# A change to a kernel

A Trainium2 kernel in raw Bass. Each change is traced through the code before it is run; then its result is given, and at the end why.

## The inputs

From the reference program:

~~~python
D_MODEL = 1024
BATCH = 1
SEQ = 256
DEPTH = 1
DEC_BATCH = 8
DEC_SEQ = 4
PAST_LEN = 2048
PAGE_SIZE = 128
HG_HEADS = 8
HG_DK = 128
HG_DV = 128
HG_DIM = HG_HEADS * HG_DK
HG_CHUNK = 32
SSD_EXPAND = 2
SSD_INNER = SSD_EXPAND * D_MODEL
SSD_HEADDIM = 64
SSD_HEADS = SSD_INNER // SSD_HEADDIM
SSD_GROUPS = 4
SSD_HPG = SSD_HEADS // SSD_GROUPS
SSD_STATE = 128
CONV_K = 4
CONV_DIM = SSD_INNER + 2 * SSD_GROUPS * SSD_STATE
SSD_CHUNK = 64
N_EXPERTS = 32
TOP_K = 4
D_FF = D_MODEL
SWIGLU_LIMIT = 7.0
SWIGLU_ALPHA = 1.702
MOE_BLOCK = 128
ALPHA = (2.0 * DEPTH) ** 0.25
BETA = (8.0 * DEPTH) ** -0.25
LN_EPS = 1e-5
RMS_EPS = 1e-6
IN_SPLITS = (HG_DIM, HG_DIM, HG_DIM, HG_DIM, SSD_INNER, CONV_DIM, SSD_HEADS, D_MODEL, D_MODEL)
N_IN = sum(IN_SPLITS)
kernel_name = 'hgrn2_mamba2_moe_deepnorm_step'
~~~

The reference program's inputs, by name, type and shape:

~~~text
x_prompt: float32 [1, 256, 1024]
x_sample: float32 [8, 4, 1024]
state_hgrn: float32 [1, 8, 8, 128, 128]
state_ssm: float32 [1, 8, 32, 64, 128]
state_conv: float32 [1, 8, 3, 3072]
hg_lower_bounds: float32 [1, 1024]
w_in: float32 [1, 1024, 11296]
hg_norm_w: float32 [1, 1024]
hg_proj: float32 [1, 1024, 1024]
conv_w: float32 [1, 4, 3072]
conv_b: float32 [1, 3072]
dt_bias: float32 [1, 32]
a_log: float32 [1, 32]
d_skip: float32 [1, 32]
ssd_norm_w: float32 [1, 2048]
ssd_proj: float32 [1, 2048, 1024]
w_out: float32 [1, 1024, 1024]
ln1_g: float32 [1, 1024]
ln1_b: float32 [1, 1024]
router_w: float32 [1, 1024, 32]
router_b: float32 [1, 32]
w_gu: float32 [1, 32, 1024, 2048]
b_gu: float32 [1, 32, 2048]
w_down: float32 [1, 32, 1024, 1024]
b_down: float32 [1, 32, 1024]
ln2_g: float32 [1, 1024]
ln2_b: float32 [1, 1024]
~~~

## The kernel

This version passes the check below. Parts that the changes do not touch are left out, as marked.

~~~python
import math
from contextlib import ExitStack, contextmanager
import concourse.bass as bass
from concourse import mybir
F32 = mybir.dt.float32
BF16 = mybir.dt.bfloat16
I32 = mybir.dt.int32
U32 = mybir.dt.uint32
ALU = mybir.AluOpType
ACT = mybir.ActivationFunctionType
AX_X = mybir.AxisListType.X
P = 128
# ... lines 13 to 40 left out
CW = 512
# ... lines 42 to 66 left out
def build(nc, x_prompt, x_sample, state_hgrn, state_ssm, state_conv, hg_lower_bounds, w_in, hg_norm_w, hg_proj,
# ... lines 68 to 82 left out
    with ctx:
        ps = ctx.enter_context(nc.psum_tensor("ps", [P, 8, 512], F32))
        ident = at("ident", 96, [P, P])
        tri = at("tri", 96.5, [P, P])
        ones = at("ones", 97, [P, P])
# ... lines 88 to 102 left out
        ring = [at(f"ring{i}", 16 * i, [P, KD, CW]) for i in range(2)]
# ... lines 104 to 111 left out
        def chunk_src(c):
            return w_k[:, :, bass.ds(c, CW)]
# ... lines 114 to 156 left out
        dstep, astep, pstep = Steps(S("dve_step")), Steps(S("act_step")), Steps(S("pool_step"))
        stored = 0
        with nc.Block() as block:
            @block.sync
            def _(sp):
                x_s = x_sample.rearrange("b s d -> (b s) d")
                sp.dma_start(xtok[:, 0, 0:CW], x_prompt[0, 0:P, 0:CW]).then_inc(s_in[0], 16)
                sp.dma_start(xtok[0:32, 2, 0:CW], x_s[:, 0:CW]).then_inc(s_in[0], 16)
                for i in range(4):
                    if i == 1:
                        for t in range(2):
                            sp.dma_start(xtok[:, t, CW:D], x_prompt[0, P * t:P * t + P, CW:D]).then_inc(s_in[1], 16)
                        sp.dma_start(xtok[0:32, 2, CW:D], x_s[:, CW:D]).then_inc(s_in[1], 16)
                    sp.dma_start(ring[0][:, 2 * i:2 * i + 2, :], w_k[:, 2 * i:2 * i + 2, C_X:C_X + CW]).then_inc(s_first[i] if i < 3 else s_w[0], 16)
                sp.dma_start(ring[1][:], chunk_src(C_X + CW)).then_inc(s_w[1], 16)
                with sp.Fori(1, 3) as i:
                    for n in range(2):
                        sp.wait_ge(s_mt, i * 8 + (4 * n - 4))
                        sp.dma_start(ring[n][:], chunk_src(i * (2 * CW) + (C_X + n * CW))).then_inc(s_w[n], 16)
                for n in range(2):
                    sp.wait_ge(s_mt, CT - 4 + 4 * n)
                    sp.dma_start(ring[n][:], chunk_src(C_F + n * CW)).then_inc(s_w[n], 16)
# ... lines 179 to 184 left out
            def _(pool):
                g = nc.gpsimd
                pstep.on(pool)
                g.memset(ones[:], 1.0).then_inc(s_ones, 1)
# ... lines 189 to 191 left out
                for band in (slice(0, 32), slice(32, 64), slice(64, 96), slice(96, 128)):
# ... lines 193 to 204 left out
                pstep(g.affine_select(out=tri[:], in_=ones[:], compare_op=ALU.is_ge, fill=0.0, base=0,
                                pattern=[[1, P]], channel_multiplier=-1))
                for r in range(4):
                    pstep(g.affine_select(out=cmask[32 * r:32 * r + 32, :], in_=ones[32 * r:32 * r + 32, 0:CH],
# ... lines 209 to 222 left out
                g.tensor_tensor(smask[:], sbatch[:], tri[0:32, 0:32], ALU.mult).then_inc(s_const, 1)
            @block.scalar
            def _(act):
                a = nc.scalar
                vr = vrows[0]
                act.dma_start(xtok[:, 1, 0:CW], x_prompt[0, P:2 * P, 0:CW]).then_inc(s_in[0], 16)
# ... lines 229 to 307 left out
            def _(pe):
                m = nc.tensor
                pe.wait_ge(s_ones, 1)
                for _ in range(12):
                    m.matmul(ps[:, 7, 0:P], ones[:], ones[:], start=True, stop=True)
# ... lines 313 to 449 left out
        q_dta = S("dta_ready")
# ... lines 451 to 535 left out
        m_p, m_g = S("block_tokens_selected"), S("block_gates_selected")
        m_x, m_xs, m_xt, m_xc = S("block_gathered"), S("block_copied"), S("block_transposed"), S("block_transposed_copied")
        m_u = S("gate_up_ready")
        m_sg, m_a = S("gate_sigmoid_ready"), S("activation_ready")
# ... lines 540 to 542 left out
        m_op = S("accumulators_opened")
# ... lines 544 to 604 left out
        xs = at("xs", 104, [P, CW])
        xe = at("xe", 106, [P, 4, 2, BLK])
        aT = at("aT", 108, [P, 4, 2, BLK])
        up = at("up", 110, [P, CW])
        sg = at("sg", 112, [P, CW])
        ysb = [at(f"ysb{i}", kb, [P, CW]) for i, kb in enumerate((96.5, 102))]
        yq = at("yq", 101, [P, 256])
# ... lines 612 to 624 left out
        lnq = at("lnq", 80, [P, 4, CW])
# ... lines 626 to 632 left out
        ACC, B_YS = (0, 1, 4, 6), 7
# ... lines 634 to 650 left out
        bands = [slice(32 * i, 32 * i + 32) for i in range(4)]
        def group(n):
            return n % 2, n // 2
        with nc.Block() as block:
            @block.sync
            def _(sp):
# ... lines 657 to 660 left out
                def chunk(c):
                    src = (C_Z + (c - 2) * CW if c < 6 else C_Q + (c - 6) * CW if c < 8 else C_V + (c - 8) * CW if c < 12
                           else C_GA + (c - 12) * CW)
# ... lines 664 to 731 left out
                for n in range(2):
                    sp.wait_ge(g_s, 6 + 2 * n)
                    sp.dma_start(ring[n][:], hg_proj[0].rearrange("(k p) n -> p k n", p=P)[:, :, CW * n:CW * n + CW]).then_inc(s_w[n], 16)
                for i in range(2, 4):
                    piece(0, i, i, m_w[i])
                for n in range(2):
                    sp.wait_ge(g_h, 4 + 4 * n)
                    sp.dma_start(ring[n][:], w_out[0].rearrange("(k p) n -> p k n", p=P)[:, :, CW * n:CW * n + CW]).then_inc(s_w[n], 16)
# ... lines 740 to 781 left out
                for n in range(5):
# ... lines 783 to 787 left out
                    cols = slice(CW * h, CW * h + CW)
# ... lines 789 to 791 left out
            def _(pool):
# ... lines 793 to 798 left out
                for q in range(SG):
                    scores = cbm[:, q, 32:T].rearrange("p (c t) -> p c t", c=2)
                    g.tensor_tensor(scores, scores, tri[:].unsqueeze(1).broadcast_to([P, 2, P]), ALU.mult).then_inc(q_neg, 1)
# ... lines 802 to 830 left out
                pstep(g.tensor_copy(trib[:], tri[:]))
                pstep(g.tensor_copy(onesb[:], ones[:]))
                pstep(g.iota(j64[:], [[BLK, 5]], base=0, channel_multiplier=0, allow_small_or_imprecise_dtypes=True))
                pstep(g.tensor_copy(tri3[:], tri[0:32, 0:32].unsqueeze(1).broadcast_to([32, 3, 32])))
# ... lines 835 to 862 left out
            def _(act):
                a = nc.scalar
                astep.on(act)
                def evacuate(i):
# ... lines 867 to 874 left out
                    elif i < I_G:
                        n, t = divmod(i - I_V, 3)
                        last = a.copy(vtok[:, t, CW * n:CW * n + CW] if t < 2 else vts[:, n, :], ps[:, b, :] if t < 2 else ps[:, b, 0:P])
                    elif i < I_GA:
                        n, t = divmod(i - I_G, 3)
                        last = a.activation(gtok[:, t, CW * n:CW * n + CW] if t < 2 else gts[:, n, :], ps[:, b, :] if t < 2 else ps[:, b, 0:P], ACT.Sigmoid)
# ... lines 881 to 1055 left out
                def normal(j, t):
# ... lines 1057 to 1059 left out
                    outs = (slice(0, P),) if rows == P else (bands[2], bands[1], bands[0])
# ... lines 1061 to 1109 left out
                def run(b, odd):
                    act.wait_ge(m_u, b + 1)
                    a.activation(sg[:], ps[:, B_G, :], ACT.Sigmoid, scale=SALPHA).then_inc(m_sg, 1)
# ... lines 1113 to 1125 left out
                    half = slice(BLK, 2 * BLK) if odd else slice(0, BLK)
                    for h in range(2):
                        a.copy(ysb[h][half, :], ps[BLK * h:BLK * h + BLK, B_Y, :]).then_inc(m_yc, 1)
# ... lines 1129 to 1137 left out
                def summed(n):
                    act.wait_ge(f_s, n + 2)
                    a.activation(lnq[:, n - 2, :], ps[:, ACC[n], :], ACT.Copy, scale=-1.0 / D, accum_out=fsum[:, n:n + 1]).then_inc(f_v, 1)
                act.wait_ge(f_s, 3)
                a.activation(junkq[:, 0, :], ps[:, B_YS, 0:256], ACT.Copy, accum_out=fsum[:, 4:5]).then_inc(f_v, 1)
# ... lines 1143 to 1147 left out
                a.activation(junkq[:, 1, :], ps[:, B_YS, 0:256], ACT.Square, bias=mu2[:, 2:3], accum_out=fsq[:, 2:3]).then_inc(f_v, 1)
# ... lines 1149 to 1152 left out
                for n in (2, 3):
                    a.activation(lnq[:, n, :], ps[:, ACC[n], :], ACT.Square, bias=mu2[:, 1:2], accum_out=fsq[:, n + 1:n + 2]).then_inc(f_v, 1)
# ... lines 1155 to 1157 left out
            def _(dve):
# ... lines 1159 to 1164 left out
                v.scalar_tensor_tensor(dta[:], dtv[:], -1.0, alog[:].unsqueeze(1).broadcast_to([P, 3, SH]),
                                       ALU.mult, ALU.mult).then_inc(q_dta, 1)
                dve.wait_ge(q_dta, 1)
# ... lines 1168 to 1315 left out
                for i in range(NPAIR + 5):
# ... lines 1317 to 1352 left out
                    if i in (9, 10):
                        part = slice(0, HH // 2) if i == 9 else slice(HH // 2, HH)
# ... lines 1355 to 1383 left out
                def chain(n):
                    half, t = group(n)
                    heads = slice(4 * half, 4 * half + 4)
# ... lines 1387 to 1399 left out
                def gated(n):
                    half, t = group(n)
                    cols = slice(512 * half, 512 * half + 512)
# ... lines 1403 to 1458 left out
                def pieces(rows):
                    if rows == P:
                        return ((slice(0, P), slice(0, CW), slice(0, CW)),)
                    return tuple((bands[r], slice(0, P), slice(P * r, P * r + P)) for r in range(4))
                def evict(j):
# ... lines 1464 to 1466 left out
                    for pr, pc, cols in pieces(rows):
                        x = xres[0:rows, t, CW * n:CW * n + CW][:, cols]
# ... lines 1469 to 1471 left out
                    dstep(v.bn_stats(bst[0:rows, t, n, :], xres[0:rows, t, CW * n:CW * n + CW]))
# ... lines 1473 to 1477 left out
                def scales(j, t):
                    rows = TILES[t][1]
                    one = slice(t, t + 1)
# ... lines 1481 to 1484 left out
                    dstep(v.scalar_tensor_tensor(lgo[0:rows, t, :], gvec[0:rows, :], nmr[0:rows, one], bvec[0:rows, :], ALU.mult, ALU.add))
                def chosen(t):
                    rows = TILES[t][1]
                    dstep(v.tensor_tensor(eg[0:rows], ecol[0:rows, :].unsqueeze(1).broadcast_to([rows, TOPK, E_]),
                                          id4[0:rows, t, :].unsqueeze(2).broadcast_to([rows, TOPK, E_]), ALU.is_equal))
                def choose(j, t, b):
                    rows = TILES[t][1]
                    dve.wait_ge(t_lg, j + 1)
                    dstep(v.scalar_tensor_tensor(lg[0:rows, t, :], ps[0:rows, b, 0:E_], var[0:rows, t:t + 1], lgo[0:rows, t, :], ALU.mult, ALU.add))
                    dstep(v.max(mx8[0:rows, t, :], lg[0:rows, t, :]))
                    dstep(v.max_index(ix8[0:rows, t, :], mx8[0:rows, t, :], lg[0:rows, t, :]))
                    dstep(v.tensor_copy(id4[0:rows, t, :], ix8[0:rows, t, 0:TOPK]))
                    chosen(t)
                    v.tensor_reduce(msk[0:rows, t, :], eg[0:rows].rearrange("p k e -> p e k"), AX_X, ALU.max).then_inc(t_mk, 1)
                def first_tokens(t):
                    rows, bank, c = ((P, 3, 0), (P, 7, 32), (96, 6, E_))[t]
                    dstep(v.tensor_tensor(dsel[0:rows, t:t + 1], ps[0:rows, bank, c:c + 1], msk[0:rows, t, 0:1], ALU.mult))
                    last = v.tensor_tensor(psel[0:rows, t, :], jcol1[0:rows, :], dsel[0:rows, t:t + 1].broadcast_to([rows, BLK]), ALU.is_equal)
                    if t == 2:
                        dstep(last)
                        last = v.tensor_copy(pselb[:], psel[0:96, 2, :])
                    last.then_inc(m_p, 1)
                def sample_residual(c):
                    cols = slice(256 * c, 256 * c + 256)
                    y = yq[bands[c], :]
                    dstep(v.tensor_tensor(y, xres[0:32, 2, cols], w5[0:32, 256 * c + 256:256 * c + 512], ALU.mult))
                    dstep(v.scalar_tensor_tensor(y, lnb[bands[c], cols], ALPHA, y, ALU.mult, ALU.add))
                both = (slice(0, CW), slice(CW, D))
                dve.wait_ge(g_xr, 48)
                evict(0)
                evict(1)
                evict(2)
                variance(2)
                scales(0, 2)
                evict(3)
                variance(0)
                scales(1, 0)
                dve.wait_ge(t_h, 1)
                for c in range(4):
                    sample_residual(c)
                evict(4)
                choose(0, 2, 2)
                choose(1, 0, 3)
                dve.wait_ge(t_c2, 1)
                dstep(v.tensor_copy(msk[0:96, 2, :], ps[0:96, 6, 0:E_]))
                first_tokens(2)
                evict(5)
                variance(1)
                dve.wait_ge(t_c2, 2)
                first_tokens(0)
                scales(2, 1)
                choose(2, 1, 2)
                v.memset(boff[:], 1.0)
                dstep(v.memset(blocks[:, 0:1], 0.0))
                dve.wait_ge(t_cm, 1)
                first_tokens(1)
                dstep(v.tensor_tensor(nb5[:], ps[:, 7, 96:128].unsqueeze(2).broadcast_to([P, E_, 5]), j64[:].unsqueeze(1).broadcast_to([P, E_, 5]), ALU.is_gt))
                dstep(v.memset(nb5[:, 0, 0:1], 1.0))
                dstep(v.tensor_tensor_scan(blocks[:, 1:1 + 5 * E_], ones[:, 0:1].broadcast_to([P, 5 * E_]), nb5[:].rearrange("p e j -> p (e j)"), 0.0,
                                           ALU.mult, ALU.add))
                before = blocks[:, 0:5 * E_].rearrange("p (e j) -> p e j", j=5)[:, :, 0]
                through = blocks[:, 1:1 + 5 * E_].rearrange("p (e j) -> p e j", j=5)[:, :, 4]
                dstep(v.tensor_scalar(lg[:, 0, :], through, prow[:, 0:1], None, ALU.is_le))
                v.tensor_reduce(ebc[:], lg[:, 0, :], AX_X, ALU.add).then_inc(t_eb, 1)
                dve.wait_ge(m_x, 2)
                v.tensor_copy(xs[:, 256:CW], ps[:, B_XB, 0:256]).then_inc(t_x0, 1)
                h, i, bank = QUARTERS[0]
                dve.wait_ge(m_xt, 1)
                for k in range(2):
                    c = P * k + BLK * h
                    last = v.tensor_scalar(xe[:, 2 * i + k, h, :], ps[:, bank, c:c + BLK], lnT2[:, k, 2 * h + i:2 * h + i + 1],
                                           lnT2[:, k, 4 + 2 * h + i:5 + 2 * h + i], ALU.mult, ALU.add)
                last.then_inc(t_x0, 1)
                dve.wait_ge(t_tb, 1)
                v.tensor_scalar(tab[0:1, 0:64], ps[0:1, B_EB, 0:64], float(E_ - 1), None, ALU.min).then_inc(t_tab, 1)
                v.tensor_scalar(tab[0:1, TAB_N:TAB_N + 1], blocks[0:1, 5 * E_:5 * E_ + 1], -1.0, None, ALU.add).then_inc(t_tab, 1)
                v.tensor_tensor(tab[0:1, TAB_F:TAB_F + 1], ps[0:1, B_EB, 1:2], ecol[0:1, 1:2], ALU.not_equal).then_inc(t_tab, 1)
                dstep(v.scalar_tensor_tensor(dest[:], before.unsqueeze(1).broadcast_to([P, 3, E_]), float(BLK),
                                             ps[:, 7, 0:96].rearrange("p (t e) -> p t e", e=E_), ALU.mult, ALU.add))
                dstep(v.tensor_tensor(dest[:], dest[:], msk[:], ALU.mult))
# ... lines 1565 to 1573 stand in the diff
                                          ALU.is_equal))
                    v.tensor_copy(pselb[:], psel[0:96, 2, :]).then_inc(m_p, 1)
                def run(b, odd, start=None):
                    e = expert(dve, b)
                    dve.wait_ge(m_p, b + 3)
                    if start != 0:
                        dve.wait_ge(m_f, b * 6 - 1)
                    if not odd:
                        dstep(v.memset(gsel[:, :, 1, :], 0.0))
                    v.tensor_tensor(gsel[:, :, 1 if odd else 0, :], psel[:], gm[:, :, bass.ds(e, 1)].broadcast_to([P, 3, BLK]), ALU.mult).then_inc(m_g, 1)
                    v.tensor_copy(esel[:], id3[:, bass.ds(e, 1)].broadcast_to([96, BLK])).then_inc(m_g, 1)
                    dstep(v.tensor_scalar(boff[:], boff[:], float(BLK), None, ALU.add))
# ... lines 1586 to 1603 stand in the diff
                dve.wait_ge(t_ex, 1)
                dstep(v.tensor_reduce(gsum[:], gt4[:], AX_X, ALU.add))
                dstep(v.reciprocal(gsum[:], gsum[:]))
                dstep(v.tensor_tensor(gt4[:], gt4[:], gsum[:].unsqueeze(2).broadcast_to([P, 3, TOPK]), ALU.mult))
                for t, (_, rows) in enumerate(TILES):
                    chosen(t)
                    dstep(v.tensor_tensor(eg[0:rows], eg[0:rows], gt4[0:rows, t, :].unsqueeze(2).broadcast_to([rows, TOPK, E_]), ALU.mult))
                    last = v.tensor_reduce(gm[0:rows, t, :], eg[0:rows].rearrange("p k e -> p e k"), AX_X, ALU.add)
                    dstep(last) if t < 2 else last.then_inc(t_ex, 1)
                dve.wait_ge(t_ex, 2)
                dve.wait_ge(t_w, 2)
                run(0, False, 0)
                run(1, True, 1)
                with turns(dve, 0, TURNS, (dstep, 33)) as it:
                    six(dve, it, end - 1, lambda it, r: run(it * 6 + (r + 2), r % 2 == 1))
                lstep.on(dve)
                def weigh2(n):
                    if n >= 2:
                        dve.wait_ge(f_v, n + 3)
                    t, cols = n // 2, both[n % 2]
                    return v.scalar_tensor_tensor(yout[t][:, cols], ps[:, ACC[n], :], mu2[:, t:t + 1], lnw2[:, cols], ALU.add, ALU.mult)
                def inverse(j, t):
                    dve.wait_ge(f_q, j + 1)
                    lstep(v.reciprocal(fvar[:, t:t + 1], fvar[:, t:t + 1]))
                def normal2(t):
                    for cols in both:
                        v.scalar_tensor_tensor(yout[t][:, cols], yout[t][:, cols], fvar[:, t:t + 1], lnb2[:, cols], ALU.mult, ALU.add).then_inc(f_y, 1)
                for n in range(2):
                    dve.wait_ge(f_s, n + 1)
                    lstep(v.bn_stats(bst2[:, n, :], ps[:, ACC[n], :]))
                lstep(v.bn_aggr(mv2[:], bst2[:]))
                v.tensor_scalar(fvar[:, 0:1], mv2[:, 1:2], LN_EPS, None, ALU.add).then_inc(f_r, 1)
                lstep(v.tensor_scalar(mu2[:, 0:1], mv2[:, 0:1], -1.0, None, ALU.mult))
                dve.wait_ge(g_ln, 16 * 12)
                weigh2(0)
                lstep(weigh2(1))
                inverse(0, 0)
                normal2(0)
                dve.wait_ge(f_v, 3)
                lstep(v.scalar_tensor_tensor(yqo[:], ps[:, B_YS, 0:256], mu2[:, 2:3], lnw4[:], ALU.add, ALU.mult))
                dve.wait_ge(f_m, 2)
                v.tensor_scalar(fvar[:, 2:3], ps[:, B_Y, 1:2], -1.0, LN_EPS, ALU.mult, ALU.add).then_inc(f_r, 1)
                dve.wait_ge(f_c, 1)
                weigh2(2)
                inverse(1, 2)
                v.scalar_tensor_tensor(yqo[:], yqo[:], fvar[:, 2:3], lnb4[:], ALU.mult, ALU.add).then_inc(f_y, 1)
                dve.wait_ge(f_v, 6)
                lstep(v.tensor_tensor(fvar[:, 1:2], fsq[:, 3:4], fsq[:, 4:5], ALU.add))
                v.tensor_scalar(fvar[:, 1:2], fvar[:, 1:2], 1.0 / D, LN_EPS, ALU.mult, ALU.add).then_inc(f_r, 1)
                lstep(weigh2(3))
                inverse(2, 1)
                normal2(1)
            @block.tensor
            def _(pe):
                m = nc.tensor
                def bank_free(i):
                    if i < I_G + 1:
                        if i > 0:
                            pe.wait_ge(q_zc, i)
                        return 7
                    pe.wait_ge(q_zc, i - 1)
# ... lines 1665 to 1676 stand in the diff
                        c = 32 * k - 32
                        m.matmul(ps[:, 4, c:c + 32], ones[:], d0, start=True, stop=False)
                        m.matmul(ps[:, 4, c:c + 32], ones[:], d1, start=False, stop=True)
                    if k == 6:
                        m.matmul(ps[0:32, 4, 160:192], sbatch[:], d2, start=True, stop=True)
                def project(i, split=False, between=False):
                    c = 1 + i // 4 if i < I_V else 12 + (i - I_GA) // 4
                    n = i % 4
                    if n == 0:
                        pe.wait_ge(*weights_of(c))
                    b = bank_free(i)
                    for k in range(KD):
                        for h in halves if split else (slice(0, P),):
                            last = m.matmul(ps[h, b, 0:T], ring[c % 2][:, k, n * P + h.start:n * P + h.stop], xT[:, k, :],
                                            start=(k == 0), stop=(k == KD - 1))
                        if between:
                            decays(k)
                    last.then_inc(q_z, 1)
                def rows_of(c, t, first=True, final=True, split=False):
                    i = I_V + 3 * (c - 8) + t
                    if t == 0 and first:
                        pe.wait_ge(*weights_of(c))
                    b = bank_free(i) if first else 7 if i < I_G else 7 - i % 2
                    t0, rows = TILES[t]
                    for k in range(0 if first else KD // 2, KD if final else KD // 2):
                        if rows == P:
                            for h in halves if split else (slice(0, P),):
                                last = m.matmul(ps[h, b, :], xT[:, k, t0 + h.start:t0 + h.stop], ring[c % 2][:, k, :], start=(k == 0), stop=(k == KD - 1))
                        else:
                            for r in range(4):
                                last = m.matmul(ps[bands[r], b, 0:P], xT[:, k, t0:t0 + rows], ring[c % 2][:, k, P * r:P * r + P],
                                                start=(k == 0), stop=(k == KD - 1))
                    if final:
# ... lines 1710 to 1715 stand in the diff
                m.matmul(ps[0:32, 5, P:2 * P], d1, tri[:], start=False, stop=True)
                m.matmul(ps[0:32, 5, 2 * P:T], d2, smask[:], start=True, stop=True)
                pe.wait_ge(q_dx, 2)
                for r in range(2):
                    last = m.matmul(ps[64 * r:64 * r + 64, 6, 0:XT_ * NB], ones[0:32, 0:64], dtb8[:, r].rearrange("p i b -> p (i b)"),
                                    start=True, stop=True)
                last.then_inc(q_A, 1)
                for g in range(SG):
                    b_, c_ = convBC[:, g, :], convBC[:, SG + g, :]
                    m.matmul(ps[:, g, T - P:SC], b_[:, 0:P], c_[:, 0:2 * P], start=True, stop=True)
                    m.matmul(ps[:, g, 32:T - P], b_[:, P:2 * P], c_[:, P:2 * P], start=True, stop=True)
                    m.matmul(ps[0:32, g, 0:32], b_[:, 2 * P:T], c_[:, 2 * P:T], start=True, stop=True).then_inc(q_cb, 1)
                project(2)
                for j in range(15):
                    t = j // 4 if j < 12 else j - 12
                    t0, rows = TILES[t]
                    if j < 4:
                        pe.wait_ge(q_cm, j + 1)
                    else:
                        pe.wait_ge(q_xv, j - 3)
                    for c in range(4):
                        src = convX[:, 4 * (j % 4) + c, t0:t0 + rows] if j < 12 else convBC[:, c, t0:t0 + rows]
                        last = m.transpose(ps[0:rows, j % 4, c * P:(c + 1) * P], src, ident[:])
                    last.then_inc(q_xp, 1)
                    if j == 5:
                        project(3)
                pe.wait_ge(q_xv, 12)
                pe.wait_ge(q_exp, 1)
                for b in range(NB):
                    project(I_Z + 2 * b, split=(b == NB - 1))
                    pe.wait_ge(r_bm, b + 1)
                    if b > 0:
                        pe.wait_ge(r_ud, 2 * b)
                        pe.wait_ge(r_iy, b)
                    for c in range(4):
                        for q in range(4):
                            last = m.matmul(ps[:, 3 + q, c * P:(c + 1) * P], xw2[bands[q], c * P:(c + 1) * P], bm[b % 2][bands[q], :],
                                            start=True, stop=True, tile_position=(32 * q, 0))
                    last.then_inc(r_up, 1)
                    project(I_Z + 2 * b + 1, split=(b == NB - 1))
                    pe.wait_ge(r_tr, b + 1)
                    pe.wait_ge(r_ud, 2 * b + 1)
                    if b == 0:
                        pe.wait_ge(q_c4, 1)
                        pe.wait_ge(q_xa, 3)
                    for c in range(4):
                        for q in range(4):
                            for j in range(4):
                                last = m.matmul(ps[bands[q], j, 0:P], cT4[bands[j], q, c, :], hT[bands[j], 4 * q:4 * q + 4, 32 * c:32 * c + 32],
                                                start=(c == 0), stop=(c == 3), tile_position=(32 * j, 32 * q))
                    last.then_inc(r_in, 1)
                def squares_of(g, split=False):
                    if g > 0:
                        pe.wait_ge(r_rs, g)
                    pe.wait_ge(r_sa, 3 * g + 3)
                    for h in halves if split else (slice(0, P),):
                        last = m.matmul(ps[h, 6, 0:T], ones[:, h], sqa[g % 2][:], start=True, stop=True)
                    last.then_inc(r_ss, 1)
                pe.wait_ge(r_ud, 2 * NB)
                for i in range(NPAIR + 5):
                    k = i - 2
                    if 0 <= k < NPAIR:
                        if k == 0:
                            pe.wait_ge(r_yi, 1)
                        if k >= 2:
                            pe.wait_ge(r_yc, k - 1)
                        pe.wait_ge(r_W, k + 2)
                        y = ps[:, 4 + k % 2, :]
                        half = [(slice(64 * r, 64 * r + 64), wbuf[k % WB][:, r, :], ws[:, 2 * k + r, :], slice(P * k + 64 * r, P * k + 64 * r + 64)) for r in range(2)]
                        for p, w, w2, x in half:
                            m.matmul(y[p, 2 * P:T], xdt[:, 2, x], w2, start=True, stop=False)
                        for p, w, w2, x in half:
                            m.matmul(y[p, 0:2 * P], xdt[:, 0, x], w[:, P:3 * P], start=False, stop=False)
                        for p, w, w2, x in half:
                            last = m.matmul(y[p, P:2 * P], xdt[:, 1, x], w[:, 0:P], start=False, stop=True)
                        last.then_inc(r_y, 1)
                    k = i - 5
                    if k in (3, 7, 11):
                        squares_of(k // 4, split=True)
                    if i < 8:
# ... lines 1796 to 1824 left out
                for t in range(2):
# ... lines 1826 to 1828 left out
                    for h in range(HH):
                        for r in range(4):
                            s = slice(P * t + CH * r, P * t + CH * r + CH)
# ... lines 1832 to 1975 left out
                for c in range(KD):
# ... lines 1977 to 1984 left out
                    if c == 3:
                        pe.wait_ge(t_gs, 1)
                        m.matmul(ps[:, 3, 0:2 * E_], ones[:], gsm[:].rearrange("p i e -> p (i e)"), start=True, stop=True).then_inc(t_gb, 1)
# ... lines 1988 to 2039 left out
                mix(5, range(4, KD))
                logits(1, 2, range(0, 4), 5)
                pe.wait_ge(t_mk, 2)
                pe.wait_ge(m_p, 1)
                m.matmul(ps[:, 3, 0:1], onesb[0:32, :], msk[0:32, 2, 0:1], start=True, stop=False)
                m.matmul(ps[:, 3, 0:1], trib[:], msk[:, 0, 0:1], start=False, stop=True).then_inc(t_c2, 1)
                m.matmul(ps[:, 7, 0:32], trib[:], msk[:, 0, :], start=False, stop=False)
                for o in (32, 96):
                    m.matmul(ps[:, 7, o:o + 32], onesb[:], msk[:, 0, :], start=False, stop=False)
                half = [slice(0, BLK), slice(BLK, 2 * BLK)]
                def first_rows(t, banks):
                    for i, bank in banks:
                        for h in range(2):
                            c = CW * h + 256 * i
                            sel, rows = (pselb[:], hp2[:, c:c + 256]) if t == 2 else (psel[:, t, :], xres[:, t, c:c + 256])
                            last = m.matmul(ps[half[h], bank, 0:256], sel, rows, start=(t == 2), stop=(t == 1))
                        if t == 1:
                            last.then_inc(m_x, 1)
                def warm(n, bank):
                    for _ in range(n):
                        m.matmul(ps[:, bank, :], onesb[0:96, :], bg3[:, 0:CW], start=True, stop=True)
                def opened(banks, cols):
                    for bank in banks:
                        last = m.matmul(ps[:, bank, cols], bg3[:, 0:P], bg3[:, cols], start=True, stop=False)
                    return last
                first, second = ((0, B_XA),), ((1, B_XB),)
                pe.wait_ge(t_hc, 4)
                turn(5, 6)
                warm(3, B_XA)
                logits(1, 2, range(4, KD), 6)
                pe.wait_ge(t_c, 3)
                first_rows(2, first + second)
                pe.wait_ge(m_p, 2)
                pe.wait_ge(t_h, 2)
                first_rows(0, first)
                warm(4, 5)
                pe.wait_ge(t_mk, 3)
                m.matmul(ps[:, 7, 96:128], onesb[:], msk[:, 1, :], start=False, stop=False)
                m.matmul(ps[:, 7, 32:64], trib[:], msk[:, 1, :], start=False, stop=True).then_inc(t_cm, 1)
                first_rows(0, second)
                pe.wait_ge(m_p, 3)
                pe.wait_ge(t_h, 3)
                first_rows(1, first + second)
                def gather(*ts):
                    for t in ts:
                        for h in range(2):
                            c = slice(CW * h, CW * h + CW)
                            sel, rows = (pselb[:], hp2[:, c]) if t == 2 else (psel[:, t, :], xres[:, t, c])
                            last = m.matmul(ps[half[h], B_X, :], sel, rows, start=(t == 2), stop=(t == 1))
                    if ts[-1] == 1:
                        last.then_inc(m_x, 1)
                def turn_x(fs=range(4), bank=B_XT):
                    src = xs[:].rearrange("q (i p k) -> q i k p", i=2, k=2)
                    for f in fs:
                        c = (f - fs[0]) * P
                        last = m.transpose(ps[:, bank, c:c + P], src[:, f // 2, f % 2, :], ident[:])
                    last.then_inc(m_xt, 1)
                def turn_a():
                    src = up[:].rearrange("q (p k) -> q k p", k=4)
                    for f in range(4):
                        last = m.transpose(ps[:, B_AT, f * P:(f + 1) * P], src[:, f, :], ident[:])
                    last.then_inc(m_at, 1)
                def turn_g():
                    for t, (t0, rows) in enumerate(TILES):
                        last = m.transpose(ps[:, B_GT, t0:t0 + rows], gsel[0:rows, t, :, :].rearrange("p h j -> p (h j)"), ident[0:rows, 0:rows])
                    last.then_inc(m_gt, 1)
                def samples(stop):
                    for q in range(4):
                        last = m.matmul(ps[32 * q:32 * q + 32, B_YS, 0:256], gT[:, SEQ:T],
                                        ysb[q // 2][:, 256 * (q % 2):256 * (q % 2) + 256], start=False, stop=stop)
                    return last
                def prompt(j, stop):
                    t = j // 2
                    return m.matmul(ps[:, ACC[j], :], gT[:, t * P:(t + 1) * P], ysb[j % 2][:], start=False, stop=stop)
                def run(b, turn0, first, odd, places=None, head=False):
                    if not head:
                        pe.wait_ge(m_xc, b + 1)
                    for i in range(6):
                        if head and i < 4:
                            pe.wait_ge(*((t_x0, 2), (t_xa, 1), (t_xa, 2), (m_xc, 1))[i])
# ... lines 2120 to 2139 stand in the diff
                                for h in range(2):
                                    m.matmul(ps[half[h], bank, :], esel[:], bg3[:, col + CW * h:col + CW * h + CW], start=False, stop=False)
                        if i == 4:
                            gather(1)
                            pe.wait_ge(m_sg, b * 2 + 2)
                            turn_g()
                            pe.wait_ge(m_a, b + 1)
                            turn_a()
                            pe.wait_ge(m_gc, b + 1)
                            pe.wait_ge(m_xs, b + 2)
                            turn_x()
# ... lines 2151 to 2156 stand in the diff
                                for h in range(2):
                                    last = m.matmul(ps[half[h], B_G, :], xe[:, 2 + k, 1, :], wgu[n][:, k, CW * h:CW * h + CW], start=False, stop=(k == 1))
                            last.then_inc(m_u, 1)
                            for k in range(2):
                                for h in range(2):
                                    last = m.matmul(ps[half[h], B_U, :], xe[:, 2 + k, 1, :], wgu[n][:, k, D + CW * h:D + CW * h + CW], start=False, stop=(k == 1))
                            last.then_inc(m_f, 1)
                            continue
                        if i < 3:
                            for k in range(2):
                                f, hx = 2 * (i % 2) + k, i // 2
                                for bank, col in ((B_G, 0), (B_U, D)):
                                    for h in range(2):
                                        last = m.matmul(ps[half[h], bank, :], xe[:, f, hx, :],
                                                        wgu[n][:, k, col + CW * h:col + CW * h + CW], start=(i == 0 and k == 0), stop=False)
                        else:
                            for k in range(4):
                                for h in range(2):
                                    last = m.matmul(ps[half[h], B_Y, :], aT[:, k, i - 4, :], wdn[n][:, k, CW * h:CW * h + CW],
                                                    start=False, stop=(i == 5 and k == 3))
                        last.then_inc(m_f, 1)
                pe.wait_ge(m_xs, 1)
                turn_x(range(0, 2), B_XTA)
                pe.wait_ge(t_eb, 1)
# ... lines 2181 to 2187 stand in the diff
                end = last_block(pe)
                with pe.Fori(0, TURNS) as it:
                    six(pe, it, end - 1, lambda it, r: run(it * 6 + (r + 2), it, 11 + 6 * r, r % 2 == 1))
                pe.wait_ge(m_gc, end + 1)
                pe.wait_ge(m_yc, end * 2 + 1)
                prompt(0, True).then_inc(f_s, 1)
                pe.wait_ge(m_yc, end * 2 + 2)
                prompt(1, True).then_inc(f_s, 1)
                samples(True).then_inc(f_s, 1)
                prompt(2, True).then_inc(f_s, 1)
                pe.wait_ge(f_k, 1)
                pe.wait_ge(f_v, 1)
                m.matmul(ps[:, B_Y, 0:1], selq[:], fsum[:, 4:5], start=True, stop=True).then_inc(f_m, 1)
                prompt(3, True).then_inc(f_s, 1)
                pe.wait_ge(f_v, 3)
                m.matmul(ps[:, B_Y, 1:2], selq[:], fsq[:, 2:3], start=True, stop=True).then_inc(f_m, 1)
_INS = ["x_prompt", "x_sample", "state_hgrn", "state_ssm", "state_conv", "hg_lower_bounds", "w_in", "hg_norm_w",
        "hg_proj", "conv_w", "conv_b", "dt_bias", "a_log", "d_skip", "ssd_norm_w", "ssd_proj", "w_out", "ln1_g",
        "ln1_b", "router_w", "router_b", "w_gu", "b_gu", "w_down", "b_down", "ln2_g", "ln2_b"]
_OUTS = [(1, SEQ, D), (NB, NS, D), (1, 1, HH, P, P), (1, 1, SH, SP_, SN), (1, 1, CK - 1, XBC),
         (1, NB, HH, P, P), (1, NB, SH, SP_, SN), (1, NB, CK - 1, XBC)]
def kernel(**inputs):
    import numpy as _np
    import concourse.bacc as _bacc
    from concourse.bass_utils import run_bass_kernel_spmd as _run
    nc = _bacc.Bacc("TRN2", target_bir_lowering=False, num_devices=1)
    arrays, args = {}, []
    for name in _INS:
        a = _np.ascontiguousarray(inputs[name])
        arrays[f"in_{name}"] = a
        args.append(nc.dram_tensor(f"in_{name}", a.shape, mybir.dt.from_np(a.dtype), kind="ExternalInput").ap())
    for i, shape in enumerate(_OUTS):
        args.append(nc.dram_tensor(f"out_{i}", shape, F32, kind="ExternalOutput").ap())
    build(nc, *args)
    r = _run(nc, [arrays], core_ids=[0])
    return tuple(r.results[0][f"out_{i}"] for i in range(len(_OUTS)))
~~~

## The check

Each version is built for the chip and then run in the instruction-level simulator with its race detector on. The run must end, and the outputs must be finite and agree with the reference within bounds. A version can fail by a data race, a semaphore race, a deadlock, NaN or inf, wrong values, a read of memory that it has not written, or a refusal by the build. The simulator fills memory that was never written with NaN and refuses most reads of bytes that still belong to an earlier tile. The race detector takes semaphore waits and drains, with what follows from them, as order. Queue order serves between TensorE's matmuls and transposes, except in the row-tile case below; on another engine it does not order a compute instruction's write after an earlier compute instruction's read, whatever the distance. It also counts as data races, when nothing orders them, two engines on one PSUM bank and 32-partition quadrant, reads included; two matmuls from different row tiles of one tiling mode into one bank and quadrant; and two Pool instructions in which different Q7 cores both read or both write the same 16 partitions, the cores being counted from each operand's start partition. A wait on an engine's compute instruction covers its earlier compute instructions. Most reads of SBUF or PSUM bytes last written under another tensor's name are refused, padding included.

## Change 1, to the kernel above

~~~diff
--- before.py
+++ after.py
@@ -1565,9 +1565,13 @@
                 def residual(t, c):
                     cols, a_cols = slice(256 * c, 256 * c + 256), slice(256 * (c % 2), 256 * (c % 2) + 256)
                     w, b = w5[:, 256 * c + 256:256 * c + 512], xres[:, 2, cols]
-                    y = ysb[1][:, a_cols] if t == 0 else w
+                    y = sg[:, a_cols] if t == 0 else w
                     dstep(v.tensor_tensor(y, xres[:, t, cols], w, ALU.mult))
                     v.tensor_tensor(ps[:, ACC[2 * t + c // 2], a_cols], y, b, ALU.add)
+                def residuals(t):
+                    dve.wait_ge(m_op, t + 1)
+                    for c in range(4):
+                        residual(t, c)
                 def tokens(e):
                     dstep(v.tensor_scalar(dsel[:].unsqueeze(2), dest[:, :, bass.ds(e, 1)], boff[:, 0:1], None, ALU.subtract))
                     dstep(v.tensor_tensor(psel[:], jcol[:].unsqueeze(1).broadcast_to([P, 3, BLK]), dsel[:].unsqueeze(2).broadcast_to([P, 3, BLK]),
@@ -1586,18 +1590,17 @@
                     dve.wait_ge(m_x, b + 2)
                     dve.wait_ge(m_g, b * 2 + 2)
                     tokens(expert(dve, b + 1))
-                    if start is not None:
-                        dve.wait_ge(m_op, start + 1)
-                        for c in range(4):
-                            residual(start, c)
-                        if start == 1:
-                            v.tensor_copy(ps[:, B_YS, 0:256], yq[:])
                     dve.wait_ge(m_sg, b * 2 + 1)
                     dstep(v.tensor_scalar(sg[:], sg[:], SGMAX, None, ALU.min))
                     v.scalar_tensor_tensor(sg[:], ps[:, B_G, :], LIMIT, sg[:], ALU.min, ALU.mult).then_inc(m_sg, 1)
                     dve.wait_ge(m_f, b * 6 + 4)
                     dstep(v.tensor_scalar(up[:], ps[:, B_U, :], LIMIT + 1.0, 1.0 - LIMIT, ALU.min, ALU.max))
                     v.tensor_tensor(up[:], sg[:], up[:], ALU.mult).then_inc(m_a, 1)
+                    if start is not None:
+                        dve.wait_ge(m_a, start + 1)
+                        residuals(start)
+                    if start == 1:
+                        v.tensor_copy(ps[:, B_YS, 0:256], yq[:])
                 dve.wait_ge(t_tab, 2)
                 end = last_block(dve)
                 v.tensor_tensor(gt4[:], mx8[:, :, 0:TOPK], mx8[:, :, 0:1].broadcast_to([P, 3, TOPK]), ALU.subtract).then_inc(t_e, 1)
@@ -1665,12 +1668,6 @@
                     return 7 - i % 2
                 halves = (slice(0, 64), slice(64, 128))
                 def decays(k):
-                    if k == 1:
-                        pe.wait_ge(q_dta, 1)
-                        m.matmul(ps[:, 4, 0:32], tri[:], d0, start=True, stop=True)
-                    if k == 2:
-                        m.matmul(ps[:, 4, 32:64], ones[:], d0, start=True, stop=False)
-                        m.matmul(ps[:, 4, 32:64], tri[:], d1, start=False, stop=True)
                     if k == 3:
                         m.matmul(ps[0:32, 4, 64:96], smask[:], d2, start=True, stop=True)
                     if k in (4, 5):
@@ -1710,6 +1707,10 @@
                         last.then_inc(q_z, 1)
                 d0, d1, d2 = dta[:, 0, :], dta[:, 1, :], dta[0:32, 2, :]
                 project(0)
+                pe.wait_ge(q_dta, 1)
+                m.matmul(ps[:, 4, 0:32], tri[:], d0, start=True, stop=True)
+                m.matmul(ps[:, 4, 32:64], ones[:], d0, start=True, stop=False)
+                m.matmul(ps[:, 4, 32:64], tri[:], d1, start=False, stop=True)
                 project(1, between=True)
                 m.matmul(ps[0:32, 5, 0:P], d0, tri[:], start=True, stop=True)
                 m.matmul(ps[0:32, 5, P:2 * P], d0, ones[:], start=True, stop=False)
@@ -2120,20 +2121,20 @@
                         n, loaded = (first + i) % RING, turn0 * 64 + 16 * ((first + i) // RING + 1)
                         if places is not None:
                             n, loaded = places[i], 16 if i < 4 else 32
-                        if i == 1 and not odd and not head:
+                        if i == 3 and not odd and not head:
+                            pe.wait_ge(m_p, b + 4)
                             pe.wait_ge(m_gc, b)
                             pe.wait_ge(m_yc, b * 2)
                             for j in range(4):
                                 prompt(j, False)
                             samples(False)
                         if i == (2 if odd else 3):
-                            if odd:
+                            if head:
+                                opened(ACC[0:2], slice(0, CW)).then_inc(m_op, 1)
+                            else:
                                 pe.wait_ge(m_yc, b * 2)
                             pe.wait_ge(m_p, b + 4)
                             gather(2, 0)
-                            if head:
-                                opened(ACC[2:4], slice(0, CW))
-                                opened((B_YS,), slice(0, 256)).then_inc(m_op, 1)
                         if i == 3:
                             pe.wait_ge(m_g, b * 2 + 2)
                             for bank, col in ((B_G, 0), (B_U, D)):
@@ -2151,6 +2152,9 @@
                             for h in range(2):
                                 m.matmul(ps[half[h], B_Y, :], esel[:], bd3[:, CW * h:CW * h + CW], start=True, stop=False)
                             pe.wait_ge(m_ac, b + 1)
+                        if i == 5 and places is not None:
+                            opened(ACC[2:4], slice(0, CW))
+                            opened((B_YS,), slice(0, 256)).then_inc(m_op, 1)
                         pe.wait_ge(m_w[n], loaded)
                         if i == 3:
                             for k in range(2):
@@ -2181,7 +2185,6 @@
                 m.matmul(ps[0:1, B_EB, 0:64], ebc[0:64, 0:1], ident[0:64, 0:64], start=True, stop=True).then_inc(t_tb, 1)
                 pe.wait_ge(t_x0, 1)
                 turn_x(range(2, 4), B_XTB)
-                opened(ACC[0:2], slice(0, CW)).then_inc(m_op, 1)
                 run(0, 0, 0, False, head=True)
                 pe.wait_ge(m_ok, 1)
                 run(1, 0, 6, True, (6, 7, 8, 9, 0, 1))
~~~

### Trace

1. The diff, in order.
 - `residual`: the scratch for `t == 0` moves from `ysb[1]` to `sg`. A helper `residuals(t)` waits on `m_op` and loops over four columns.
 - DVE `run`: the residual block and the `yq` copy to bank 7 move from after `tokens` to after the `m_a` increment, behind a wait on `m_a`.
 - `decays`: the k = 1 and k = 2 matmuls (bank 4, columns 0:64) and the `q_dta` wait leave the loop. They now stand between `project(0)` and `project(1)`.
 - PE `run`: the `prompt`/`samples` flush moves from i == 1 to i == 3, with a new `m_p` wait. `opened(ACC[0:2])` moves from before `run(0)` into its i == 3. `opened(ACC[2:4])` and `B_YS` move from `run(0)` i == 3 to `run(1)` i == 5.

2. Decay matmuls. Can the earlier `pe.wait_ge(q_dta, 1)` deadlock? It used to stand inside `project(1)` at k = 1, before that call's `last.then_inc(q_z, 1)`. So `q_dta` could not depend on `project(1)` finishing. The one remaining difference is the `bank_free(1)` wait `q_zc >= 1`, which now comes after. That increment follows the evacuation of `project(0)`, already issued. No cycle arises.

3. The same matmuls as accesses. `tri` and `ones` come from the first block. `dta` is covered by `q_dta`. In bank 4 the order is unchanged: 0:32 with start; 32:64 with start and then an accumulate; then 64:96 and on. The Trainium skill's PSUM page says a start clears the bits of the whole bank, not its data; each group is closed before the next start, so nothing is lost. Could another engine be on bank 4 before `q_zc` reaches 1? DVE's accesses before the `dta` instruction are covered by `q_dta`. ACT's opening instructions are left out, so that small part stays unseen.

4. Scratch in `sg`, shape [P, 512], with `a_cols` 0:256 and 256:512. Its last reader is `v.tensor_tensor(up[:], sg[:], up[:], ALU.mult).then_inc(m_a, 1)`. In `run(0)` the new `dve.wait_ge(m_a, 1)` waits for it, closing write after read. Column step c = 2 overwrites the half that c = 0's add read. The dstep of c = 1 follows that add on DVE and is waited on, which covers it. The bytes are written under `sg` just before being read, so no foreign name is involved.

5. Does ACT's block 1 sigmoid hit `sg` during the residuals? ACT waits `m_u >= 2`. PE gives that at i == 3 of `run(1)`, after `pe.wait_ge(m_g, b * 2 + 2)`, value 4. DVE makes the third and fourth `m_g` increments in `run(1)`, after all of `residuals(0)`. A wait on them covers the earlier instructions, so the sigmoid is ordered. For t = 1 the scratch is `w`, so `sg` is not touched.

6. Accumulator opening. `ACC = (0, 1, 4, 6)`. Head i == 3 opens banks 0 and 1 and raises `m_op` to 1. DVE's `residuals(0)` writes `ACC[0]` and `ACC[1]` after `m_op >= 1`. `run(1)` is the only call with `places`, so its i == 5 opens banks 4 and 6 and bank 7 columns 0:256, raising `m_op` to 2. `residuals(1)` writes `ACC[2]`, `ACC[3]`, and then `yq` goes to bank 7. Opening and seed remain paired, and `m_op` has one incrementing engine. Each open sets the bits, and per the Trainium skill's PSUM page a VectorE write leaves them, so later matmuls without start add onto the seed.

7. Deadlock trial. In `run(0)` PE reaches i == 3 and posts `m_op`, then waits `m_p >= 4`. The three `first_tokens` plus `tokens` in DVE `run(0)` make 4, before the residuals. At i == 4 it waits `m_a >= 1`, also before them. In `run(1)` PE waits `m_p >= 5` at i == 2, `m_g >= 4` at i == 3 and `m_a >= 2` at i == 4, all ahead of DVE's `m_op >= 2`. PE posts the latter at i == 5 with no need of `residuals(1)`. The chain proceeds.

8. First flush, b = 2. Does it see all seeds? The waits are `m_p >= 6`, `m_gc >= 2`, `m_yc >= 4`. Increment 6 of `m_p` is from DVE `run(2)`'s `tokens`, after `residuals(1)` and the `yq` copy in `run(1)`. The added wait thus covers the seeds, which the moved flush needs. DVE gets there by `m_x >= 4` (two from `first_rows`, one each from blocks 0 and 1) and its own `m_g >= 6`, with no need of PE's i == 3 in block 2.

9. Middle and last trips. For b = 4, the flush waits `m_p >= 8`, `m_gc >= 4`, `m_yc >= 8`. ACT replaces `gT` only after block 4's `turn_g` at i == 4, and `ysb` only after block 4's down product, so both still hold the pair 2 and 3. The `m_yc` wait also stands before `gather(2, 0)` on the even path, and again before odd i == 2. The final flush after the loop is unchanged, and its pairing by parity holds.

10. Loop bookkeeping. `turns(dve, 0, TURNS, (dstep, 33))` counts, for six runs, 12 from `tokens`, 6 `boff`, 6 `sg`, 6 `up`, 3 memsets: 33. Residual steps occur only in `run(0)` and `run(1)`, outside the loop, so the constant holds.

11. Later reads of `w5`, `xres` and `yq`. `yq` at 101 to 102 KiB lies between `ysb0` (96.5 to 98.5) and `ysb1` (102), so ACT's copies miss it. Could a DMA land on `w5` during the delayed residuals, if its gate was an `m_f` value that formerly covered them? The address of `w5` and the SP gates are left out. The printed lines show no such overlap.

12. `opened` at i == 5 touches banks 4, 6, 7. DVE's last earlier read of bank 7, for `dest`, precedes `run(0)`. Operands are those of the old call, legal for TensorE.

13. Weighing. No printed line gives a certain fault. The riskiest new accesses are the delayed seeds against the first flush, closed by `pe.wait_ge(m_p, b + 4)`, and the `sg` scratch, closed by `m_a` and `m_g`. What is left is a possible race with an unseen load or bank 4 user. The forecast is a pass.

Verdict before the run: it passes the check (chance of passing: 77 in 100).

### Result

The version passed the check. It also gave the right result on a Trainium2 chip.

## Why change 1 passed

A near version failed with a data race:

~~~text
PsumBankConflict: PSUM bank conflict (core 0): PE WRITE(ps) and the earlier DVE WRITE(ps) both use PSUM bank 4, partitions 0-31, and nothing orders them: the earlier instruction is DVE instruction #573 and engine PE is only synchronized with DVE instructions through #569.
Prior Instruction I-3644 : DVE TensorTensor wait:S[dve_step]>=204 out=[dt.float32@ps_set+2304:[[4096, 128], [1, 256]]] in=[dt.float32@w5_994_set+512:[[1280, 128], [1, 256]], dt.float32@xres_940_set+2304:[[3072, 128], [1, 256]]] op=AluOpType.add 
[cut]
~~~

From that version to this one:

~~~diff
--- before.py
+++ after.py
@@ -2123,4 +2123,5 @@
                             n, loaded = places[i], 16 if i < 4 else 32
                         if i == 3 and not odd and not head:
+                            pe.wait_ge(m_p, b + 4)
                             pe.wait_ge(m_gc, b)
                             pe.wait_ge(m_yc, b * 2)
~~~

The delayed seeds were the likeliest break. The change moves `residuals(1)` and the `yq` copy behind block 1's `m_a` increment. Before it, the residuals preceded that increment, so PE's `pe.wait_ge(m_a, b + 1)` in block 1 ordered them ahead of block 2's flush at `i == 1`.

Now the flush is at `i == 3` behind `pe.wait_ge(m_p, b + 4)`. For b = 2 that is 6: three increments from `first_tokens` and one from `tokens` in each of DVE's runs 0, 1 and 2. The sixth is issued after `residuals(1)` and the `yq` copy. The deciding rule is the checker's: a wait on an engine's compute instruction covers its earlier compute instructions.

The near version lacks only this line. Its DVE #573 adds from `w5+512` and `xres+2304` into `ps+2304`, which is t = 1, c = 1: bank 4, columns 256:512. PE was synchronized through #569, likely the `m_a` increment, since two instructions per column make #573 the add of c = 1. The PE write is likely `prompt(2, False)` into `ACC[2]`; the message cuts it off. The later `m_p` wait before `gather(2, 0)` came after the flush. A PE write beside a DVE access in one bank and quadrant is also a hardware collision by the Trainium skill's PSUM page; the near version on a chip is not run.

The trace in hindsight. Step 8 decided it: it counted `m_p >= 6` to DVE `run(2)`'s `tokens`, after both delayed seed writes, and called the added wait the one the moved flush needs. The near version's message confirms that need.

The recounts agree: 4 `m_p` increments by the end of `tokens` in `run(0)`, `m_x >= 4` for DVE `run(2)`, and 12 + 6 + 6 + 6 + 3 = 33 steps.

Steps 3, 9 and 11 lean on left-out ACT or SP lines, and step 4 on the unprinted body of `Steps`. The pass found no race in the simulated run from step 3's possible bank 4 user or step 11's possible load over `w5`.

To carry over. When PSUM seed writes move behind the increment that the consumer's engine used to wait on, count which later increment now covers them, and check that its wait stands before the first accumulating matmul into those banks, not merely before a later one.
